# A change to a kernel

A Trainium2 kernel in Tile. Each change is traced through the code before it is run; then its result is given, and at the end why.

## The inputs

From the reference program:

~~~python
D_MODEL = 1024
BATCH = 1
SEQ = 256
DEPTH = 2
MLA_HEADS = 8
MLA_Q_RANK = 256
MLA_KV_RANK = 128
MLA_NOPE = 64
MLA_ROPE = 32
MLA_V = 64
MOBA_HEADS = 8
MOBA_HEAD_DIM = 64
MOBA_BLOCK = 256
MOBA_TOPK = 3
MOBA_Q_CHUNK = 32
RET_HEADS = 4
RET_QK_DIM = 64
RET_V_DIM = 128
RET_CHUNK = 128
RET_THETA = 10000.0
ROPE_THETA = 500000.0
PARTIAL_ROPE_DIV = 4
ATTN_Q_BLOCK = 128
D_FF = 4 * D_MODEL
NORM_EPS = 1e-6
GN_EPS = 1e-5
NEG_INF = -1e30
MOBA_W = MOBA_HEADS * MOBA_HEAD_DIM
RET_QK_W = RET_HEADS * RET_QK_DIM
RET_V_W = RET_HEADS * RET_V_DIM
MLA_OUT_W = MLA_HEADS * MLA_V
IN_SPLIT_SIZES = (MLA_Q_RANK, MLA_KV_RANK, MLA_ROPE,
                  MOBA_W, MOBA_W, MOBA_W,
                  RET_QK_W, RET_QK_W, RET_V_W, RET_V_W,
                  D_MODEL, D_MODEL, D_MODEL)
IN_COLS = sum(IN_SPLIT_SIZES)
IN_SPLIT_IDX = tuple(int(i) for i in np.cumsum(IN_SPLIT_SIZES)[:-1])
kernel_name = "hybrid_mla_moba_retention_block"
_drawn_inputs = setup_inputs
def setup_inputs(seed: int = 0) -> dict:
    key = jax.random.key(seed)
    ks = jax.random.split(key, 18)
    def dense(k, shape):
        return jax.random.normal(k, shape, jnp.float32) * (shape[-2] ** -0.5)
    def gain(k, shape):
        return 1.0 + 0.02 * jax.random.normal(k, shape, jnp.float32)
    L = DEPTH
    return {
        "x": jax.random.normal(ks[0], (BATCH, SEQ, D_MODEL), jnp.float32),
        "attn_norm": gain(ks[1], (L, D_MODEL)),
        "w_in": dense(ks[2], (L, D_MODEL, IN_COLS)),
        "mla_q_norm": gain(ks[3], (L, MLA_Q_RANK)),
        "mla_kv_norm": gain(ks[4], (L, MLA_KV_RANK)),
        "mla_w_q_up": dense(ks[5], (L, MLA_Q_RANK, MLA_HEADS * (MLA_NOPE + MLA_ROPE))),
        "mla_w_kv_up": dense(ks[6], (L, MLA_KV_RANK, MLA_HEADS * (MLA_NOPE + MLA_V))),
        "ret_gn_w": gain(ks[7], (L, RET_V_W)),
        "ret_gn_b": 0.02 * jax.random.normal(ks[8], (L, RET_V_W), jnp.float32),
        "w_branch_mla": dense(ks[9], (L, MLA_OUT_W, D_MODEL)),
        "w_branch_moba": dense(ks[10], (L, MOBA_W, D_MODEL)),
        "w_branch_ret": dense(ks[11], (L, RET_V_W, D_MODEL)),
        "w_out": dense(ks[12], (L, D_MODEL, D_MODEL)),
        "mlp_norm": gain(ks[13], (L, D_MODEL)),
        "w_mlp_up": dense(ks[14], (L, D_MODEL, D_FF)),
        "w_mlp_down": dense(ks[15], (L, D_FF, D_MODEL)),
        "final_norm": gain(ks[16], (D_MODEL,)),
    }
def setup_inputs(seed=0):
    import zlib
    import numpy as np
    out = dict(_drawn_inputs(seed))
    spreads = {}
    factors = {'attn_norm': 2.888,
     'mla_q_norm': 8.0,
     'mla_kv_norm': 8.0,
     'ret_gn_w': 6.8,
     'ret_gn_b': 7.147,
     'final_norm': 8.154,
     'mlp_norm': 5.223}
    for name, (base, spread) in spreads.items():
        noise = np.random.default_rng([zlib.crc32(name.encode()), seed]).standard_normal(out[name].shape)
        drawn = base * np.exp(spread * noise) if base else spread * noise
        out[name] = __import__('jax').numpy.asarray(drawn.astype(out[name].dtype))
    for name, factor in factors.items():
        out[name] = (out[name] * factor).astype(out[name].dtype)
    return out
~~~

## The kernel

This version passes the check below.

~~~python
from contextlib import ExitStack
import concourse.bass as bass
import concourse.tile as tile
from concourse import mybir
from concourse._compat import with_exitstack
F32 = mybir.dt.float32
F32R = mybir.dt.float32r
AF = mybir.ActivationFunctionType
ALU = mybir.AluOpType
AX = mybir.AxisListType
P = 128
D = 1024
S = 256
NT = S // P
L = 2
KD = D // P
DFF = 4096
NF = DFF // P
EPS = 1e-6
GN_EPS = 1e-5
NEG_INF = -1e30
MLA_H, MLA_QR, MLA_KVR, NOPE, ROPE, VD = 8, 256, 128, 64, 32, 64
QKD = NOPE + ROPE
MB_H, MB_D = 8, 64
RT_H, RT_K, RT_V = 4, 64, 128
C_MLA = range(0, 416)
C_MQ, C_MK, C_MV = range(416, 928), range(928, 1440), range(1440, 1952)
C_RQK, C_RV, C_RG = range(1952, 2464), range(2464, 2976), 2976
C_GMLA, C_GMOBA, C_GRET = 3488, 4512, 5536
C_QNOPE = [QKD * h + i for h in range(MLA_H) for i in range(NOPE)]
C_QROPE = [
    QKD * h + NOPE + 16 * half + i for p in range(0, MLA_H, 2) for half in range(2) for h in (p, p + 1) for i in range(16)
]
C_KV = [P * h + o + i for o in (0, NOPE) for h in range(MLA_H) for i in range(64)]
def weight_plan():
    plan = []
    def block(key, name, kt, cols, per):
        for j in range(0, kt, per):
            plan.append(((*key, j // per), name, (j, per), cols))
    def span(c, n):
        return range(c, c + n)
    for l in range(L):
        block((l, "b0"), "w_in", KD, C_MLA, 2)
        block((l, "mq"), "w_in", KD, C_MQ, 2)
        block((l, "mk"), "w_in", KD, C_MK, 2)
        block((l, "qrope"), "mla_w_q_up", 2, C_QROPE, 2)
        block((l, "qnope"), "mla_w_q_up", 2, C_QNOPE, 2)
        block((l, "kvup"), "mla_w_kv_up", 1, C_KV, 1)
        block((l, "mv"), "w_in", KD, C_MV, 2)
        for n in range(KD):
            block((l, "gmla", n), "w_in", KD, span(C_GMLA + P * n, P), KD)
        for n in range(KD):
            block((l, "gmoba", n), "w_in", KD, span(C_GMOBA + P * n, P), KD)
        for j in range(4):
            block((l, "bmla", j), "w_branch_mla", 4, span(2 * P * j, 2 * P), 4)
        block((l, "rqk"), "w_in", KD, C_RQK, 2)
        block((l, "rv"), "w_in", KD, C_RV, 2)
        for n in range(4):
            block((l, "rg", n), "w_in", KD, span(C_RG + P * n, P), KD)
        for j in range(4):
            block((l, "bmoba", j), "w_branch_moba", 4, span(2 * P * j, 2 * P), 4)
        for n in range(KD):
            block((l, "gret", n), "w_in", KD, span(C_GRET + P * n, P), KD)
        for j in range(4):
            block((l, "bret", j), "w_branch_ret", 4, span(2 * P * j, 2 * P), 4)
        for n in range(KD):
            block((l, "wout", n), "w_out", KD, span(P * n, P), KD)
        for f in range(NF + 1):
            if f < NF:
                block((l, "up", f), "w_mlp_up", KD, span(P * f, P), KD)
            if f > 0:
                plan.append(((l, "down", f - 1, 0), "w_mlp_down", (f - 1, 1), range(D)))
    at, offset = {}, 0
    for key, name, (j, n), cols in plan:
        at[key] = (offset, n, len(cols))
        offset += P * n * len(cols)
    return plan, at, offset
K_ID = 0
K_MASK = K_ID + P
K_DEC = K_MASK + 2 * P
K_COS_MLA = K_DEC + RT_H * 3 * P
K_SIN_MLA = K_COS_MLA + NT * 32
K_COS_MB = K_SIN_MLA + NT * 32
K_SIN_MB = K_COS_MB + NT * 8
K_COS_RT = K_SIN_MB + NT * 8
K_SIN_RT = K_COS_RT + NT * 32
K_END = K_SIN_RT + NT * 32
G_ATT, G_MLP, G_FIN = 0, L * KD, 2 * L * KD
G_CQ = G_FIN + KD
G_GN = G_CQ + L * 3
G_END = G_GN + L * 2 * RT_H
@with_exitstack
def trunk(ctx: ExitStack, tc: tile.TileContext, x, wts, consts, gains, out):
    nc = tc.nc
    _, where, _ = weight_plan()
    cp = ctx.enter_context(tc.tile_pool(name="cp", bufs=1))
    wp = ctx.enter_context(tc.tile_pool(name="wp", bufs=1))
    sb = ctx.enter_context(tc.tile_pool(name="sb", bufs=1))
    ps = ctx.enter_context(tc.tile_pool(name="ps", bufs=1, space=bass.MemoryType.PSUM))
    X = [cp.tile([P, 2, S], F32, name=f"x{i}") for i in range(KD // 2)]
    K = cp.tile([P, K_END], F32, name="K")
    G = cp.tile([P, G_END], F32, name="G")
    nc.scalar.dma_start(G, gains)
    ident = K[:, K_ID : K_ID + P]
    mask = K[:, K_MASK : K_MASK + 2 * P]
    neghalf = cp.tile([P, 8], F32, name="neghalf")
    nc.gpsimd.memset(neghalf, -0.5)
    ones = cp.tile([P, 8], F32, name="ones")
    nc.gpsimd.memset(ones, 1.0)
    zf = cp.tile([1, P], F32, name="zf")
    nc.gpsimd.memset(zf, 0.0)
    zero = cp.tile([1, P], F32R, name="zero")
    nc.vector.tensor_copy(zero, zf)
    krx = [cp.tile([P, P], F32, name=f"krx{t}") for t in range(NT)]
    for t in range(NT):
        nc.gpsimd.memset(krx[t], 0.0)
    def load_w(*key):
        offset, n, c = where[key]
        sz = n * c
        raw = wp.tile([P, 1024], F32, name="raw", bufs=4)
        nc.sync.dma_start(
            raw[:, :sz], bass.AP(tensor=wts.tensor, offset=wts.offset + offset, ap=[[sz, P], [1, sz]])
        )
        hi = wp.tile([P, 1024], F32R, name="whi", bufs=6)
        lo = wp.tile([P, 1024], F32R, name="wlo", bufs=6)
        nc.scalar.activation(hi[:, :sz], raw[:, :sz], AF.Copy)
        nc.vector.tensor_sub(lo[:, :sz], raw[:, :sz], hi[:, :sz].bitcast(F32))
        return (
            hi[:, :sz].rearrange("p (k c) -> p k c", k=n),
            lo[:, :sz].rearrange("p (k c) -> p k c", k=n),
        )
    def acc_tile(name="acc"):
        return ps.tile([P, 512], F32, name=name, tag="acc", bufs=4)
    def misc_tile(name="misc"):
        return ps.tile([P, 512], F32, name=name, tag="misc", bufs=4)
    def w2k(name):
        return sb.tile([P, 512], F32, name=name, tag="w2k", bufs=W2K)
    def t4(name):
        return sb.tile([P, 4, S], F32R, name=name, tag="t4", bufs=T4)
    def three(o, ah, al, bh, bl, start, stop):
        nc.tensor.matmul(o, ah, bh, start=start, stop=False)
        nc.tensor.matmul(o, ah, bl, start=False, stop=False)
        nc.tensor.matmul(o, al, bh, start=False, stop=stop)
    def gain(c):
        return G[:, c : c + 1]
    def halves(tile_):
        return tile_.rearrange("p (two s) -> p two s", two=2)
    def small(name):
        return sb.tile([P, 8], F32, name=name, tag="st", bufs=12)
    def split(src, hi, lo, scale):
        nc.scalar.activation(hi, src, AF.Copy, scale=scale)
        nc.vector.scalar_tensor_tensor(lo, src, scale, hi.bitcast(F32), op0=ALU.mult, op1=ALU.subtract)
    def split_plain(src, hi, lo):
        nc.scalar.activation(hi, src, AF.Copy)
        nc.vector.tensor_sub(lo, src, hi.bitcast(F32))
    def chunk(n):
        return X[n // 2][:, n % 2, :]
    class Normed:
        def __init__(self, g0):
            self.g0 = g0
            self.hi = [t4(f"xh{i}") for i in range(2)]
            self.lo = [t4(f"xl{i}") for i in range(2)]
            self.sum = sb.tile([P, S], F32, name="sqsum", bufs=1)
        def take(self, n):
            x_n = chunk(n)
            split(x_n, self.hi[n // 4][:, n % 4, :], self.lo[n // 4][:, n % 4, :], gain(self.g0 + n))
            if n == 0:
                nc.gpsimd.tensor_mul(self.sum, x_n, x_n)
            else:
                sq = sb.tile([P, S], F32, name="xsq", bufs=2)
                nc.gpsimd.tensor_mul(sq, x_n, x_n)
                nc.gpsimd.tensor_add(self.sum, self.sum, sq)
        def k(self, k):
            return self.hi[k // 4][:, k % 4, :], self.lo[k // 4][:, k % 4, :]
        def stats(self):
            pt = misc_tile("pss")
            for t in range(NT):
                nc.tensor.matmul(pt[:, t : t + 1], self.sum[:, P * t : P * t + P], ones[:, 0:1], start=True, stop=True)
            self.r = inv_rms(pt)
            self.col = [self.r[:, t : t + 1] for t in range(NT)]
        def stats_row(self):
            pb = along_free(self.r)
            self.row = sb.tile([P, S], F32, name="rrow", bufs=2)
            nc.scalar.activation(self.row, pb, AF.Copy)
    def inv_rms(pt):
        v = small("ms")
        nc.vector.tensor_scalar(v[:, 0:NT], pt[:, 0:NT], 1.0 / D, EPS, op0=ALU.mult, op1=ALU.add)
        nc.gpsimd.tensor_tensor(v[:, NT : 2 * NT], v[:, 0:NT], neghalf[:, 0:NT], op=ALU.pow)
        return v[:, NT : 2 * NT]
    def along_free(r):
        pb = misc_tile("prb")
        for t in range(NT):
            nc.tensor.transpose(pb[:, P * t : P * t + P], r[:, t : t + 1].to_broadcast([P, P]), ident)
        return pb[:, 0:S]
    def project(l, key, xn, n, done=None, before=None):
        accs = []
        def unit(j):
            if j == 0:
                accs.extend(acc_tile() for _ in range(NT))
            if before:
                before(j)
            wh, wl = load_w(l, key, j)
            for kk in range(2):
                k = 2 * j + kk
                ah, al = xn.k(k)
                for t in range(NT):
                    sl = slice(P * t, P * t + P)
                    three(accs[t][:, :n], ah[:, sl], al[:, sl], wh[:, kk, :], wl[:, kk, :], k == 0, k == KD - 1)
            if j == 3:
                done(accs)
        for j in range(KD // 2):
            prog.append(((key, j), lambda j=j: unit(j)))
    def project_t(l, key, n, xn, o):
        wh, wl = load_w(l, key, n, 0)
        for k in range(KD):
            xh, xl = xn.k(k)
            three(o, wh[:, k, :], wl[:, k, :], xh, xl, k == 0, k == KD - 1)
    def rope(xv, c0, s0, t, n, h, w=None):
        w = w or n
        cos = K[:, c0 + t * w : c0 + t * w + n][:, None, None, :].to_broadcast([P, h, 2, n])
        sin = K[:, s0 + t * w : s0 + t * w + n][:, None, None, :].to_broadcast([P, h, 2, n])
        a = sb.tile([P, 512], F32, name="ropea", bufs=1)
        b = sb.tile([P, 512], F32, name="ropeb", bufs=1)
        av = a[:, : 2 * h * n].rearrange("p (h two n) -> p h two n", h=h, two=2)
        bv = b[:, : 2 * h * n].rearrange("p (h two n) -> p h two n", h=h, two=2)
        nc.vector.tensor_mul(av, xv, cos)
        nc.vector.tensor_mul(bv, xv, sin)
        nc.vector.tensor_sub(xv[:, :, 0, :], av[:, :, 0, :], bv[:, :, 1, :])
        nc.vector.tensor_add(xv[:, :, 1, :], av[:, :, 1, :], bv[:, :, 0, :])
    def attention_head(o, qT, kT, vs, scale):
        got = {}
        def scores():
            s_ps = misc_tile("ps_s")
            q, k = qT(), kT()
            nc.tensor.matmul(s_ps[:, 0:P], q[:, 0:P], k[:, 0:P], start=True, stop=True)
            nc.tensor.matmul(s_ps[:, P : 3 * P], q[:, P:S], k[:, 0:S], start=True, stop=True)
            p = sb.tile([P, 3 * P], F32, name="prob", bufs=3)
            m = small("smx")
            nc.vector.tensor_tensor_reduce(
                p[:, 0:P], s_ps[:, 0:P], mask[:, P : 2 * P], 1.0, NEG_INF, ALU.add, ALU.max, m[:, 0:1]
            )
            nc.vector.tensor_tensor_reduce(
                p[:, P : 3 * P], s_ps[:, P : 3 * P], mask, 1.0, NEG_INF, ALU.add, ALU.max, m[:, 1:2]
            )
            nc.vector.tensor_scalar(m[:, 2:4], m[:, 0:2], -scale, None, op0=ALU.mult)
            spans = ((0, P), (P, 3 * P))
            for i, (a, b) in enumerate(spans):
                nc.scalar.activation(
                    p[:, a:b], p[:, a:b], AF.Exp, bias=m[:, 2 + i : 3 + i], scale=scale, accum_out=m[:, 4 + i : 5 + i]
                )
            nc.vector.reciprocal(m[:, 6:8], m[:, 4:6])
            for i, (a, b) in enumerate(spans):
                nc.vector.tensor_scalar(p[:, a:b], p[:, a:b], m[:, 6 + i : 7 + i], None, op0=ALU.mult)
            got["p"] = p
        def turn():
            pt = misc_tile("ps_pt")
            for i, src in enumerate((0, P, 2 * P)):
                nc.tensor.transpose(pt[:, P * i : P * i + P], got["p"][:, src : src + P], ident)
            pT = sb.tile([P, 3 * P], F32, name="probT", bufs=2)
            nc.scalar.activation(pT, pt[:, : 3 * P], AF.Copy)
            got["pT"] = pT
        def values():
            dst, v, pT = o(), vs(), got["pT"]
            nc.tensor.matmul(dst, v[0], pT[:, 0:S], start=True, stop=False)
            nc.tensor.matmul(dst[:, P:S], v[1], pT[:, S : 3 * P], start=False, stop=True)
        return scores, turn, values
    def attention(oT, qT, kT, vs, scale, first):
        o_ps = {}
        def o_of(h):
            if h % 2 == 0:
                o_ps[h // 2] = misc_tile("po")
            return o_ps[h // 2][64 * (h % 2) : 64 * (h % 2) + 64, 0:S]
        def out(h):
            i = h // 2
            split_plain(o_ps[i][:, 0:S], oT[0][:, i, :], oT[1][:, i, :])
        for h in range(8):
            steps = attention_head(
                lambda h=h: o_of(h), lambda h=h: qT(h), lambda h=h: kT(h), lambda h=h: vs(h), scale
            )
            for lag, step in zip((0, 2, 3), steps):
                at(first + h + lag, step)
            if h % 2:
                at(first + h + 3, lambda h=h: out(h))
    def gates(l, key, xn):
        th = []
        acc = []
        def unit(n):
            if n % 2 == 0:
                acc.append(acc_tile())
            project_t(l, key, n, xn, acc[-1][:, S * (n % 2) : S * (n % 2) + S])
            if n % 2:
                z = w2k("th")
                nc.vector.tensor_mul(halves(z), halves(acc[-1]), xn.row[:, None, :].to_broadcast([P, 2, S]))
                nc.scalar.activation(z, z, AF.Tanh, scale=0.5)
                th.append(z)
        for n in range(KD):
            prog.append(((key, n), lambda n=n: unit(n)))
        return th
    def branch(l, key, oT, th, merged, mT=None):
        def unit(j):
            acc = acc_tile()
            wh, wl = load_w(l, key, j, 0)
            for i in range(2):
                cs = slice(P * i, P * i + P)
                for k in range(4):
                    three(
                        acc[:, S * i : S * i + S], wh[:, k, cs], wl[:, k, cs], oT[0][:, k, :], oT[1][:, k, :], k == 0, k == 3
                    )
            if len(merged) <= j:
                m = w2k("merged")
                merged.append(m)
                nc.vector.scalar_tensor_tensor(m, th[j], 1.0, acc, op0=ALU.add, op1=ALU.mult)
            else:
                nc.vector.scalar_tensor_tensor(th[j], th[j], 1.0, acc, op0=ALU.add, op1=ALU.mult)
                nc.vector.tensor_add(merged[j], merged[j], th[j])
            if mT is not None:
                if not mT:
                    mT.extend(([t4("mTh0"), t4("mTh1")], [t4("mTl0"), t4("mTl1")]))
                hi, lo = (o[j // 2][:, 2 * (j % 2) : 2 * (j % 2) + 2, :].rearrange("p k s -> p (k s)") for o in mT)
                split_plain(merged[j], hi, lo)
        for j in range(4):
            prog.append(((key, j), lambda j=j: unit(j)))
    prog, steps = [], {}
    def at(slot, step):
        steps.setdefault(slot, []).append(step)
    def slot(key, j):
        return [k for k, _ in prog].index((key, j))
    def run():
        for i, (_, unit) in enumerate(prog):
            unit()
            for step in steps.get(i, ()):
                step()
        prog.clear()
        steps.clear()
    def layer(l, xn, before):
        c0 = []
        c, mla, mqkv, rqkv = {}, {}, {}, {}
        def b0_done(accs):
            if l == 0:
                nc.sync.dma_start(K, consts)
            xn.stats()
            for t in range(NT):
                ct = w2k("c0")
                c0.append(ct)
                nc.scalar.activation(ct[:, :416], accs[t][:, :416], AF.Copy, scale=xn.col[t])
                m = small("ssc")
                junk = sb.tile([P, S], F32, name="junk", tag="xsq", bufs=2)
                nc.scalar.activation(junk, ct[:, 0:MLA_QR], AF.Square, accum_out=m[:, 0:1])
                nc.scalar.activation(junk[:, :MLA_KVR], ct[:, MLA_QR : MLA_QR + MLA_KVR], AF.Square, accum_out=m[:, 1:2])
                nc.vector.tensor_scalar(m[:, 2:3], m[:, 0:1], 1.0 / MLA_QR, EPS, op0=ALU.mult, op1=ALU.add)
                nc.vector.tensor_scalar(m[:, 3:4], m[:, 1:2], 1.0 / MLA_KVR, EPS, op0=ALU.mult, op1=ALU.add)
                nc.gpsimd.tensor_tensor(m[:, 4:6], m[:, 2:4], neghalf[:, 0:2], op=ALU.pow)
                nc.vector.tensor_scalar(ct[:, 0:MLA_QR], ct[:, 0:MLA_QR], m[:, 4:5], None, op0=ALU.mult)
                kv = ct[:, MLA_QR : MLA_QR + MLA_KVR]
                nc.vector.tensor_scalar(kv, kv, m[:, 5:6], None, op0=ALU.mult)
                kr = ct[:, 384:416].rearrange("p (h two n) -> p h two n", h=1, two=2)
                rope(kr, K_COS_MLA, K_SIN_MLA, t, 16, 1, 32)
                for i in range(2):
                    dst = krx[t][:, 64 * (1 - i) : 64 * (1 - i) + 64].rearrange("p (two n) -> p two n", two=2)
                    nc.vector.tensor_copy(dst[:, :, 16 * i : 16 * i + 16], kr[:, 0, :, :])
        project(l, "b0", xn, 416, b0_done, before)
        def moba_done(key):
            def done(accs):
                dst = mqkv[key] = [w2k(key) for _ in range(NT)]
                for t in range(NT):
                    nc.scalar.activation(dst[t], accs[t], AF.Copy, scale=xn.col[t])
                    if key != "mv":
                        xv = dst[t].rearrange("p (h d) -> p h d", h=MB_H)[:, :, 0:16]
                        rope(xv.rearrange("p h (two n) -> p h two n", two=2), K_COS_MB, K_SIN_MB, t, 8, MB_H)
            return done
        project(l, "mq", xn, 512, moba_done("mq"))
        at(slot("mq", 1), xn.stats_row)
        project(l, "mk", xn, 512, moba_done("mk"))
        def c_turn():
            c["h"], c["l"] = t4("cTh"), t4("cTl")
            mla["Q"] = sb.tile([P, MLA_H, S], F32, name="Q", bufs=1)
            KK = mla["K"] = sb.tile([P, MLA_H, S], F32, name="KK", bufs=1)
            mla["v"] = [w2k("vml") for _ in range(NT)]
            pts = [misc_tile("pct") for _ in range(2)]
            for k in range(3):
                pt = pts[k // 2][:, (k % 2) * S : (k % 2) * S + S]
                for t in range(NT):
                    nc.tensor.transpose(pt[:, P * t : P * t + P], c0[t][:, P * k : P * k + P], ident)
            pkr = pts[1][:, S : 2 * S]
            for t in range(NT):
                nc.tensor.transpose(pkr[:, P * t : P * t + P], krx[t], ident)
            for k in range(3):
                pt = pts[k // 2][:, (k % 2) * S : (k % 2) * S + S]
                split(pt, c["h"][:, k, :], c["l"][:, k, :], gain(G_CQ + 3 * l + k))
            krT = sb.tile([P, S], F32, name="krT", bufs=1)
            nc.scalar.activation(krT, pkr, AF.Copy)
            nc.vector.tensor_copy(KK[0:64, 1::2, :], krT[0:64, None, :].to_broadcast([64, 4, S]))
            nc.vector.tensor_copy(KK[64:P, 0::2, :], krT[64:P, None, :].to_broadcast([64, 4, S]))
        at(slot("mk", 1), c_turn)
        def nope(dst, w, ks):
            for b in range(2):
                acc = acc_tile()
                for i in range(2):
                    cs = slice(P * (2 * b + i), P * (2 * b + i) + P)
                    for j, k in enumerate(ks):
                        three(
                            acc[:, S * i : S * i + S], w[0][:, j, cs], w[1][:, j, cs], c["h"][:, k, :], c["l"][:, k, :],
                            j == 0, j == len(ks) - 1,
                        )
                nc.scalar.activation(dst[0:64, 4 * b : 4 * b + 4 : 2, :], halves(acc)[0:64], AF.Copy)
                nc.scalar.activation(dst[64:P, 4 * b + 1 : 4 * b + 4 : 2, :], halves(acc)[64:P], AF.Copy)
        def qrope():
            wh, wl = load_w(l, "qrope", 0)
            qr = mla["qr"] = halves(w2k("qr"))
            for t in range(NT):
                acc = acc_tile()
                sl = slice(P * t, P * t + P)
                for k in range(2):
                    three(acc[:, :S], c["h"][:, k, sl], c["l"][:, k, sl], wh[:, k, :], wl[:, k, :], k == 0, k == 1)
                nc.scalar.activation(qr[:, t, :], acc[:, :S], AF.Copy)
                rope(qr[:, t, :].rearrange("p (h two n) -> p h two n", h=4, two=2), K_COS_MLA, K_SIN_MLA, t, 32, 4)
        def qnope():
            nope(mla["Q"], load_w(l, "qnope", 0), (0, 1))
        def kvup():
            wh, wl = load_w(l, "kvup", 0)
            nope(mla["K"], (wh[:, :, 0:512], wl[:, :, 0:512]), (2,))
            for t in range(NT):
                acc = acc_tile()
                sl = slice(P * t, P * t + P)
                three(acc, c["h"][:, 2, sl], c["l"][:, 2, sl], wh[:, 0, 512:1024], wl[:, 0, 512:1024], True, True)
                nc.scalar.activation(mla["v"][t], acc, AF.Copy)
        def qr_turn():
            pq = misc_tile("pqr")
            for i in range(2):
                for t in range(NT):
                    nc.tensor.transpose(
                        pq[:, (2 * i + t) * P : (2 * i + t + 1) * P], mla["qr"][:, t, P * i : P * i + P], ident
                    )
            for b in range(2):
                src = halves(pq)[64 * b : 64 * b + 64]
                nc.vector.tensor_copy(mla["Q"][64:P, 2 * b :: 4, :], src)
                nc.vector.tensor_copy(mla["Q"][0:64, 2 * b + 1 :: 4, :], src)
        prog.append((("qrope", 0), qrope))
        prog.append((("qnope", 0), qnope))
        prog.append((("kvup", 0), kvup))
        project(l, "mv", xn, 512, moba_done("mv"))
        at(slot("mv", 0), qr_turn)
        omlaT, omobaT, oretT = [], [], []
        th_mla = gates(l, "gmla", xn)
        first = slot("mv", 1)
        at(first, lambda: omlaT.extend((t4("omlah"), t4("omlal"))))
        attention(
            omlaT, lambda h: mla["Q"][:, h, :], lambda h: mla["K"][:, h, :],
            lambda h: [v[:, VD * h : VD * h + VD] for v in mla["v"]], QKD**-0.5, first,
        )
        th_moba = gates(l, "gmoba", xn)
        merged, mT = [], []
        branch(l, "bmla", omlaT, th_mla, merged)
        first = slot("gmla", 6)
        at(first, lambda: omobaT.extend((t4("omobah"), t4("omobal"))))
        qkT = {}
        def moba_turn(i):
            pt = misc_tile("pqk")
            for a, key in enumerate(("mq", "mk")):
                for t in range(NT):
                    nc.tensor.transpose(
                        pt[:, (2 * a + t) * P : (2 * a + t + 1) * P], mqkv[key][t][:, P * i : P * i + P], ident
                    )
            qkT[i] = sb.tile([P, 2, S], F32, name="mobaT", tag="qkT", bufs=3)
            nc.vector.tensor_copy(qkT[i].rearrange("p j s -> p (j s)"), pt)
        for i in range(4):
            at(first + 2 * i - 1, lambda i=i: moba_turn(i))
        attention(
            omobaT,
            lambda h: qkT[h // 2][64 * (h % 2) : 64 * (h % 2) + 64, 0, :],
            lambda h: qkT[h // 2][64 * (h % 2) : 64 * (h % 2) + 64, 1, :],
            lambda h: [v[:, 64 * h : 64 * h + 64] for v in mqkv["mv"]], MB_D**-0.5, first,
        )
        def ret_done(key):
            def done(accs):
                dst = rqkv[key] = [w2k(key) for _ in range(NT)]
                for t in range(NT):
                    nc.scalar.activation(dst[t], accs[t], AF.Copy, scale=xn.col[t])
                    if key == "rqk":
                        xv = dst[t].rearrange("p (h two n) -> p h two n", h=2 * RT_H, two=2)
                        rope(xv, K_COS_RT, K_SIN_RT, t, 32, 2 * RT_H)
            return done
        rT, or_ps, aT, rg, oret = [], [], {}, [], []
        def ret_turn(a):
            pt = misc_tile("prt")
            for i in range(2):
                for t in range(NT):
                    nc.tensor.transpose(
                        pt[:, (2 * i + t) * P : (2 * i + t + 1) * P],
                        rqkv["rqk"][t][:, 256 * a + P * i : 256 * a + P * i + P], ident,
                    )
            dst = sb.tile([P, 2, S], F32, name="retT", tag="qkT", bufs=3)
            nc.vector.tensor_copy(dst.rearrange("p j s -> p (j s)"), pt)
            rT.append(dst)
        def ret_scores(h):
            i, pb = h // 2, 64 * (h % 2)
            qT, kT = rT[0][pb : pb + 64, i, :], rT[1][pb : pb + 64, i, :]
            s_ps = misc_tile("ps_r")
            nc.tensor.matmul(s_ps[:, 0:S], kT[:, 0:P], qT, start=True, stop=True)
            nc.tensor.matmul(s_ps[:, S : 3 * P], kT[:, P:S], qT[:, P:S], start=True, stop=True)
            aT[h] = sb.tile([P, 3 * P], F32, name="retA", tag="prob", bufs=3)
            nc.vector.tensor_mul(aT[h], s_ps[:, : 3 * P], K[:, K_DEC + 384 * h : K_DEC + 384 * h + 384])
        def ret_values(h):
            if h == 0:
                or_ps.extend(misc_tile("por") for _ in range(NT))
            rv, cs = rqkv["rv"], slice(RT_V * h, RT_V * h + RT_V)
            nc.tensor.matmul(or_ps[0][:, cs], aT[h][:, 0:P], rv[0][:, cs], start=True, stop=True)
            nc.tensor.matmul(or_ps[1][:, cs], aT[h][:, P:S], rv[0][:, cs], start=True, stop=False)
            nc.tensor.matmul(or_ps[1][:, cs], aT[h][:, S : 3 * P], rv[1][:, cs], start=False, stop=True)
        def group_norm():
            for t in range(NT):
                o = w2k("oret")
                oret.append(o)
                st = sb.tile([P, RT_H, 6], F32, name="gst", bufs=2)
                mv = sb.tile([P, RT_H, 2], F32, name="gmv", bufs=2)
                ve = small("gve")
                for h in range(RT_H):
                    nc.vector.bn_stats(st[:, h, :], or_ps[t][:, RT_V * h : RT_V * h + RT_V])
                    nc.vector.bn_aggr(mv[:, h, :], st[:, h, :])
                nc.vector.tensor_scalar(ve[:, 0:RT_H], mv[:, :, 1], GN_EPS, None, op0=ALU.add)
                nc.gpsimd.tensor_tensor(ve[:, RT_H : 2 * RT_H], ve[:, 0:RT_H], neghalf[:, 0:RT_H], op=ALU.pow)
                for h in range(RT_H):
                    cs = slice(RT_V * h, RT_V * h + RT_V)
                    nc.vector.tensor_scalar(
                        o[:, cs], or_ps[t][:, cs], mv[:, h, 0:1], ve[:, RT_H + h : RT_H + h + 1],
                        op0=ALU.subtract, op1=ALU.mult,
                    )
        def oret_turn(i):
            if i == 0:
                oretT.extend((t4("oreth"), t4("oretl")))
            pt = misc_tile("pot")
            y = w2k("oy")
            for kk in range(2):
                k = 2 * i + kk
                cs = slice(S * kk, S * kk + S)
                for t in range(NT):
                    nc.tensor.transpose(
                        pt[:, (2 * kk + t) * P : (2 * kk + t + 1) * P], oret[t][:, P * k : P * k + P], ident
                    )
                g = G_GN + 2 * RT_H * l + k
                nc.vector.tensor_scalar(y[:, cs], pt[:, cs], gain(g), gain(g + RT_H), op0=ALU.mult, op1=ALU.add)
            nc.vector.scalar_tensor_tensor(y, y, 0.5, rg[i], op0=ALU.mult, op1=ALU.mult)
            split_plain(y, *(o[:, 2 * i : 2 * i + 2, :].rearrange("p k s -> p (k s)") for o in oretT))
        project(l, "rqk", xn, 512, ret_done("rqk"))
        project(l, "rv", xn, 512, ret_done("rv"))
        rg_acc = []
        def rg_unit(n):
            if n % 2 == 0:
                rg_acc.append(acc_tile())
            acc = rg_acc[-1]
            project_t(l, "rg", n, xn, acc[:, S * (n % 2) : S * (n % 2) + S])
            if n % 2:
                z, th = w2k("rg"), w2k("tg")
                nc.vector.tensor_mul(halves(z), halves(acc), xn.row[:, None, :].to_broadcast([P, 2, S]))
                nc.scalar.activation(th, z, AF.Tanh, scale=0.5)
                nc.vector.scalar_tensor_tensor(z, th, 1.0, z, op0=ALU.add, op1=ALU.mult)
                rg.append(z)
        for n in range(RT_H):
            prog.append((("rg", n), lambda n=n: rg_unit(n)))
        branch(l, "bmoba", omobaT, th_moba, merged)
        th_ret = gates(l, "gret", xn)
        branch(l, "bret", oretT, th_ret, merged, mT)
        for a in range(2):
            at(slot("rv", 1 + a), lambda a=a: ret_turn(a))
        for h in range(RT_H):
            at(slot("rg", 0) + h, lambda h=h: ret_scores(h))
            at(slot("rg", 1) + h, lambda h=h: ret_values(h))
        at(slot("bmoba", 1), group_norm)
        for i in range(2):
            at(slot("gret", 0) + i, lambda i=i: oret_turn(i))
        xm = []
        def out_part(w, acc, ks):
            for k in ks:
                mh, ml = (o[k // 4][:, k % 4, :] for o in mT)
                three(acc[:, :S], w[0][:, k, :], w[1][:, k, :], mh, ml, k == 0, k == KD - 1)
        def out_done(n, acc):
            nc.vector.scalar_tensor_tensor(chunk(n), acc[:, :S], 0.5, chunk(n), op0=ALU.mult, op1=ALU.add)
            xm[0].take(n)
        def wout(n):
            w, acc = load_w(l, "wout", n, 0), acc_tile()
            out_part(w, acc, range(KD))
            out_done(n, acc)
        def wout_first():
            xm.append(Normed(G_MLP + KD * l))
            two = [(load_w(l, "wout", n, 0), acc_tile()) for n in range(2)]
            for ks in (range(6), range(6, KD)):
                for w, acc in two:
                    out_part(w, acc, ks)
            for n in range(2):
                out_done(n, two[n][1])
        prog.append((("wout", 0), wout_first))
        for n in range(2, KD):
            prog.append((("wout", n), lambda n=n: wout(n)))
        run()
        xm = xm[0]
        accs = [acc_tile() for _ in range(4)]
        def up(f):
            u = misc_tile("pup")
            project_t(l, "up", f, xm, u[:, 0:S])
            if f == 0:
                xm.stats()
                xm.stats_row()
            r = sb.tile([P, S], F32, name="relu", bufs=2)
            nc.vector.scalar_tensor_tensor(r, u[:, 0:S], 0.0, xm.row, op0=ALU.max, op1=ALU.mult)
            s = sb.tile([P, S], F32, name="sq", bufs=2)
            nc.scalar.activation(s, r, AF.Square)
            hi = sb.tile([P, S], F32R, name="sqh", bufs=LAST + 1)
            lo = sb.tile([P, S], F32R, name="sql", bufs=LAST + 1)
            split_plain(s, hi, lo)
            return hi, lo
        def down(w, h2, n, stop):
            cs = slice(P * n, P * n + P)
            o = accs[n // 2][:, S * (n % 2) : S * (n % 2) + S]
            three(o, w[0][:, 0, cs], w[1][:, 0, cs], *h2, False, stop and n % 2 == 1)
        h2 = {}
        for f in range(NF):
            h2[f] = up(f)
            if f == 1:
                for a in accs:
                    nc.tensor.matmul(a, zero, zero[:, 0:1].to_broadcast([1, 512]), start=True, stop=False)
            if 0 < f < NF - LAST + 1:
                w = load_w(l, "down", f - 1, 0)
                for n in range(KD):
                    down(w, h2[f - 1], n, False)
        ws = [load_w(l, "down", f, 0) for f in range(NF - LAST, NF)]
        last = l == L - 1
        xn = None if last else Normed(G_ATT + KD * (l + 1))
        pt = [misc_tile("pfs") for _ in range(NT)] if last else None
        for n in range(KD):
            for i in range(LAST):
                down(ws[i], h2[NF - LAST + i], n, i == LAST - 1)
            if n % 2 == 0:
                continue
            for m in (n - 1, n):
                nc.vector.tensor_add(chunk(m), chunk(m), accs[n // 2][:, S * (m % 2) : S * (m % 2) + S])
                if not last:
                    xn.take(m)
                else:
                    sq = sb.tile([P, S], F32, name="fsq", tag="xsq", bufs=2)
                    nc.scalar.activation(sq, chunk(m), AF.Square)
                    for t in range(NT):
                        nc.tensor.matmul(
                            pt[t][:, 0:1], sq[:, P * t : P * t + P], ones[:, 0:1], start=m == 0, stop=m == KD - 1
                        )
        return xn or pt
    def first_x(j):
        nc.sync.dma_start(X[j], x[:, 2 * j : 2 * j + 2, :])
        for n in (2 * j, 2 * j + 1):
            xn.take(n)
    xn = Normed(G_ATT)
    for l in range(L):
        xn = layer(l, xn, first_x if l == 0 else None)
    v = small("msf")
    for t in range(NT):
        nc.vector.tensor_scalar(v[:, t : t + 1], xn[t][:, 0:1], 1.0 / D, EPS, op0=ALU.mult, op1=ALU.add)
    nc.gpsimd.tensor_tensor(v[:, NT : 2 * NT], v[:, 0:NT], neghalf[:, 0:NT], op=ALU.pow)
    row = along_free(v[:, NT : 2 * NT])
    for n in range(KD):
        if n % 2 == 0:
            y = halves(w2k("y"))
        nc.vector.scalar_tensor_tensor(y[:, n % 2, :], chunk(n), gain(G_FIN + n), row, op0=ALU.mult, op1=ALU.mult)
        if n % 2:
            nc.sync.dma_start(out[:, n - 1 : n + 1, :], y)
W2K = 17
T4 = 9
LAST = 2
def constants():
    import numpy as np
    f = np.float32
    K = np.zeros((P, K_END), f)
    i = np.arange(P)
    K[:, K_ID : K_ID + P] = np.eye(P, dtype=f)
    K[:, K_MASK + P : K_MASK + 2 * P] = np.where(i[None, :] <= i[:, None], 0.0, NEG_INF)
    for h in range(RT_H):
        lg = np.log(1.0 - 2.0 ** (-5.0 - h))
        diff = np.arange(S)[None, :] - i[:, None]
        dec = np.where(diff >= 0, np.exp(lg * np.maximum(diff, 0)), 0.0) * RT_K**-0.5
        K[:, K_DEC + 384 * h : K_DEC + 384 * h + S] = dec
        K[:, K_DEC + 384 * h + S : K_DEC + 384 * h + 384] = dec[:, :P]
    for c, s, dim, theta in (
        (K_COS_MLA, K_SIN_MLA, ROPE, 500000.0),
        (K_COS_MB, K_SIN_MB, MB_D // 4, 500000.0),
        (K_COS_RT, K_SIN_RT, RT_K, 10000.0),
    ):
        n = dim // 2
        inv = f(1.0) / (f(theta) ** (np.arange(0, dim, 2, dtype=f) / f(dim)))
        ang = np.arange(S, dtype=f)[:, None] * inv[None, :].astype(f)
        two = 2 if c == K_COS_MLA else 1
        w = two * n
        for t in range(NT):
            K[:, c + t * w : c + t * w + w] = np.tile(np.cos(ang[P * t : P * t + P]), two)
            K[:, s + t * w : s + t * w + w] = np.tile(np.sin(ang[P * t : P * t + P]), two)
    return K
def kernel(**inputs):
    import numpy as np
    import concourse.bacc as bacc
    from concourse.bass_utils import run_bass_kernel_spmd as run
    a = {k: np.ascontiguousarray(v) for k, v in inputs.items()}
    assert a["x"].shape == (1, S, D) and a["w_in"].shape == (L, D, 6560)
    plan, _, total = weight_plan()
    wts = np.empty(total, np.float32)
    at = 0
    for key, name, (j, n), cols in plan:
        w = a[name][key[0]][P * j : P * (j + n)]
        w = w[:, cols.start : cols.stop] if isinstance(cols, range) else w[:, cols]
        u = w.reshape(n, P, len(cols)).transpose(1, 0, 2)
        wts[at : at + u.size] = u.reshape(-1)
        at += u.size
    gains = np.empty((P, G_END), np.float32)
    for l in range(L):
        gains[:, G_ATT + KD * l : G_ATT + KD * l + KD] = a["attn_norm"][l].reshape(KD, P).T
        gains[:, G_MLP + KD * l : G_MLP + KD * l + KD] = a["mlp_norm"][l].reshape(KD, P).T
        gains[:, G_CQ + 3 * l : G_CQ + 3 * l + 2] = a["mla_q_norm"][l].reshape(2, P).T
        gains[:, G_CQ + 3 * l + 2] = a["mla_kv_norm"][l]
        for i, name in enumerate(("ret_gn_w", "ret_gn_b")):
            c = G_GN + (2 * l + i) * RT_H
            gains[:, c : c + RT_H] = a[name][l].reshape(RT_H, P).T
    gains[:, G_FIN : G_FIN + KD] = a["final_norm"].reshape(KD, P).T
    arrays = {
        "x": np.ascontiguousarray(a["x"].reshape(S, KD, P).transpose(2, 1, 0)),
        "wts": wts,
        "consts": constants(),
        "gains": gains,
    }
    nc = bacc.Bacc("TRN2", target_bir_lowering=False, num_devices=1)
    args = [nc.dram_tensor(n, v.shape, mybir.dt.from_np(v.dtype), kind="ExternalInput").ap() for n, v in arrays.items()]
    args.append(nc.dram_tensor("y", (P, KD, S), F32, kind="ExternalOutput").ap())
    with tile.TileContext(nc, schedule_with_timeline_sim=True) as tc:
        trunk(tc, *args)
    r = run(nc, [arrays], core_ids=[0])
    return np.ascontiguousarray(r.results[0]["y"].transpose(2, 1, 0)).reshape(1, S, D)
~~~

## The check

Each version is built for the chip and then run in the instruction-level simulator with its race detector on. The run must end, and the outputs must be finite and agree with the reference within bounds. A version can fail by a data race, a semaphore race, a deadlock, NaN or inf, wrong values, a read of memory that it has not written, or a refusal by the build. The simulator fills memory that was never written with NaN and refuses most reads of bytes that still belong to an earlier tile. Tile gives a tile its slot at its first write; tiles of one tag take their slots in the order in which the code first writes them, while other ready work may be reordered; a deadlock over slots is found when the kernel is built.

## Change 1, to the kernel above

~~~diff
--- before.py
+++ after.py
@@ -16,6 +16,7 @@
 KD = D // P
 DFF = 4096
 NF = DFF // P
+LAG = 2
 EPS = 1e-6
 GN_EPS = 1e-5
 NEG_INF = -1e30
@@ -32,6 +33,8 @@
     QKD * h + NOPE + 16 * half + i for p in range(0, MLA_H, 2) for half in range(2) for h in (p, p + 1) for i in range(16)
 ]
 C_KV = [P * h + o + i for o in (0, NOPE) for h in range(MLA_H) for i in range(64)]
+def per_b0(l):
+    return 2 if l else 1
 def weight_plan():
     plan = []
     def block(key, name, kt, cols, per):
@@ -40,7 +43,7 @@
     def span(c, n):
         return range(c, c + n)
     for l in range(L):
-        block((l, "b0"), "w_in", KD, C_MLA, 2)
+        block((l, "b0"), "w_in", KD, C_MLA, per_b0(l))
         block((l, "mq"), "w_in", KD, C_MQ, 2)
         block((l, "mk"), "w_in", KD, C_MK, 2)
         block((l, "qrope"), "mla_w_q_up", 2, C_QROPE, 2)
@@ -65,11 +68,11 @@
             block((l, "bret", j), "w_branch_ret", 4, span(2 * P * j, 2 * P), 4)
         for n in range(KD):
             block((l, "wout", n), "w_out", KD, span(P * n, P), KD)
-        for f in range(NF + 1):
+        for f in range(NF + LAG):
             if f < NF:
                 block((l, "up", f), "w_mlp_up", KD, span(P * f, P), KD)
-            if f > 0:
-                plan.append(((l, "down", f - 1, 0), "w_mlp_down", (f - 1, 1), range(D)))
+            if f >= LAG:
+                plan.append(((l, "down", f - LAG, 0), "w_mlp_down", (f - LAG, 1), range(D)))
     at, offset = {}, 0
     for key, name, (j, n), cols in plan:
         at[key] = (offset, n, len(cols))
@@ -77,14 +80,14 @@
     return plan, at, offset
 K_ID = 0
 K_MASK = K_ID + P
-K_DEC = K_MASK + 2 * P
-K_COS_MLA = K_DEC + RT_H * 3 * P
+K_COS_MLA = K_MASK + 2 * P
 K_SIN_MLA = K_COS_MLA + NT * 32
 K_COS_MB = K_SIN_MLA + NT * 32
 K_SIN_MB = K_COS_MB + NT * 8
 K_COS_RT = K_SIN_MB + NT * 8
 K_SIN_RT = K_COS_RT + NT * 32
-K_END = K_SIN_RT + NT * 32
+K_DEC = K_SIN_RT + NT * 32
+K_END = K_DEC + RT_H * 3 * P
 G_ATT, G_MLP, G_FIN = 0, L * KD, 2 * L * KD
 G_CQ = G_FIN + KD
 G_GN = G_CQ + L * 3
@@ -98,7 +101,8 @@
     sb = ctx.enter_context(tc.tile_pool(name="sb", bufs=1))
     ps = ctx.enter_context(tc.tile_pool(name="ps", bufs=1, space=bass.MemoryType.PSUM))
     X = [cp.tile([P, 2, S], F32, name=f"x{i}") for i in range(KD // 2)]
-    K = cp.tile([P, K_END], F32, name="K")
+    K = cp.tile([P, K_DEC], F32, name="K")
+    DEC = cp.tile([P, K_END - K_DEC], F32, name="DEC")
     G = cp.tile([P, G_END], F32, name="G")
     nc.scalar.dma_start(G, gains)
     ident = K[:, K_ID : K_ID + P]
@@ -194,21 +198,22 @@
         return pb[:, 0:S]
     def project(l, key, xn, n, done=None, before=None):
         accs = []
+        per = where[l, key, 0][1]
         def unit(j):
             if j == 0:
                 accs.extend(acc_tile() for _ in range(NT))
             if before:
                 before(j)
             wh, wl = load_w(l, key, j)
-            for kk in range(2):
-                k = 2 * j + kk
+            for kk in range(per):
+                k = per * j + kk
                 ah, al = xn.k(k)
                 for t in range(NT):
                     sl = slice(P * t, P * t + P)
                     three(accs[t][:, :n], ah[:, sl], al[:, sl], wh[:, kk, :], wl[:, kk, :], k == 0, k == KD - 1)
-            if j == 3:
+            if per * (j + 1) == KD:
                 done(accs)
-        for j in range(KD // 2):
+        for j in range(KD // per):
             prog.append(((key, j), lambda j=j: unit(j)))
     def project_t(l, key, n, xn, o):
         wh, wl = load_w(l, key, n, 0)
@@ -320,6 +325,11 @@
                 split_plain(merged[j], hi, lo)
         for j in range(4):
             prog.append(((key, j), lambda j=j: unit(j)))
+    warm = cp.tile([1, 8], F32, name="warm")
+    nc.scalar.activation(warm, zf[:, 0:8], AF.Exp)
+    pw = misc_tile("warm")
+    for i in range(WARM):
+        nc.tensor.matmul(pw, zero, zero[:, 0:1].to_broadcast([1, 512]), start=True, stop=True)
     prog, steps = [], {}
     def at(slot, step):
         steps.setdefault(slot, []).append(step)
@@ -335,9 +345,11 @@
     def layer(l, xn, before):
         c0 = []
         c, mla, mqkv, rqkv = {}, {}, {}, {}
-        def b0_done(accs):
+        b0 = []
+        def c_norms():
+            accs = b0
             if l == 0:
-                nc.sync.dma_start(K, consts)
+                nc.sync.dma_start(K, consts[:, :K_DEC])
             xn.stats()
             for t in range(NT):
                 ct = w2k("c0")
@@ -358,7 +370,7 @@
                 for i in range(2):
                     dst = krx[t][:, 64 * (1 - i) : 64 * (1 - i) + 64].rearrange("p (two n) -> p two n", two=2)
                     nc.vector.tensor_copy(dst[:, :, 16 * i : 16 * i + 16], kr[:, 0, :, :])
-        project(l, "b0", xn, 416, b0_done, before)
+        project(l, "b0", xn, 416, b0.extend, before)
         def moba_done(key):
             def done(accs):
                 dst = mqkv[key] = [w2k(key) for _ in range(NT)]
@@ -369,7 +381,10 @@
                         rope(xv.rearrange("p h (two n) -> p h two n", two=2), K_COS_MB, K_SIN_MB, t, 8, MB_H)
             return done
         project(l, "mq", xn, 512, moba_done("mq"))
+        at(slot("mq", 0), c_norms)
         at(slot("mq", 1), xn.stats_row)
+        if l == 0:
+            at(slot("mq", 3), lambda: nc.sync.dma_start(DEC, consts[:, K_DEC:]))
         project(l, "mk", xn, 512, moba_done("mk"))
         def c_turn():
             c["h"], c["l"] = t4("cTh"), t4("cTl")
@@ -408,7 +423,7 @@
             wh, wl = load_w(l, "qrope", 0)
             qr = mla["qr"] = halves(w2k("qr"))
             for t in range(NT):
-                acc = acc_tile()
+                acc = misc_tile()
                 sl = slice(P * t, P * t + P)
                 for k in range(2):
                     three(acc[:, :S], c["h"][:, k, sl], c["l"][:, k, sl], wh[:, k, :], wl[:, k, :], k == 0, k == 1)
@@ -499,7 +514,7 @@
             nc.tensor.matmul(s_ps[:, 0:S], kT[:, 0:P], qT, start=True, stop=True)
             nc.tensor.matmul(s_ps[:, S : 3 * P], kT[:, P:S], qT[:, P:S], start=True, stop=True)
             aT[h] = sb.tile([P, 3 * P], F32, name="retA", tag="prob", bufs=3)
-            nc.vector.tensor_mul(aT[h], s_ps[:, : 3 * P], K[:, K_DEC + 384 * h : K_DEC + 384 * h + 384])
+            nc.vector.tensor_mul(aT[h], s_ps[:, : 3 * P], DEC[:, 384 * h : 384 * h + 384])
         def ret_values(h):
             if h == 0:
                 or_ps.extend(misc_tile("por") for _ in range(NT))
@@ -597,15 +612,14 @@
         def up(f):
             u = misc_tile("pup")
             project_t(l, "up", f, xm, u[:, 0:S])
-            if f == 0:
-                xm.stats()
-                xm.stats_row()
+            return u
+        def squared_relu(u):
             r = sb.tile([P, S], F32, name="relu", bufs=2)
             nc.vector.scalar_tensor_tensor(r, u[:, 0:S], 0.0, xm.row, op0=ALU.max, op1=ALU.mult)
             s = sb.tile([P, S], F32, name="sq", bufs=2)
             nc.scalar.activation(s, r, AF.Square)
-            hi = sb.tile([P, S], F32R, name="sqh", bufs=LAST + 1)
-            lo = sb.tile([P, S], F32R, name="sql", bufs=LAST + 1)
+            hi = sb.tile([P, S], F32R, name="sqh", bufs=LAG + 2)
+            lo = sb.tile([P, S], F32R, name="sql", bufs=LAG + 2)
             split_plain(s, hi, lo)
             return hi, lo
         def down(w, h2, n, stop):
@@ -613,40 +627,43 @@
             o = accs[n // 2][:, S * (n % 2) : S * (n % 2) + S]
             three(o, w[0][:, 0, cs], w[1][:, 0, cs], *h2, False, stop and n % 2 == 1)
         h2 = {}
+        first = [up(f) for f in range(LAG)]
+        xm.stats()
+        xm.stats_row()
+        for a in accs:
+            nc.tensor.matmul(a, zero, zero[:, 0:1].to_broadcast([1, 512]), start=True, stop=False)
         for f in range(NF):
-            h2[f] = up(f)
-            if f == 1:
-                for a in accs:
-                    nc.tensor.matmul(a, zero, zero[:, 0:1].to_broadcast([1, 512]), start=True, stop=False)
-            if 0 < f < NF - LAST + 1:
-                w = load_w(l, "down", f - 1, 0)
+            h2[f] = squared_relu(first[f] if f < LAG else up(f))
+            if f >= LAG:
+                w = load_w(l, "down", f - LAG, 0)
                 for n in range(KD):
-                    down(w, h2[f - 1], n, False)
-        ws = [load_w(l, "down", f, 0) for f in range(NF - LAST, NF)]
+                    down(w, h2[f - LAG], n, False)
+        ws = [load_w(l, "down", f, 0) for f in range(NF - LAG, NF)]
         last = l == L - 1
         xn = None if last else Normed(G_ATT + KD * (l + 1))
         pt = [misc_tile("pfs") for _ in range(NT)] if last else None
         for n in range(KD):
-            for i in range(LAST):
-                down(ws[i], h2[NF - LAST + i], n, i == LAST - 1)
+            for i in range(LAG):
+                down(ws[i], h2[NF - LAG + i], n, i == LAG - 1)
             if n % 2 == 0:
                 continue
             for m in (n - 1, n):
                 nc.vector.tensor_add(chunk(m), chunk(m), accs[n // 2][:, S * (m % 2) : S * (m % 2) + S])
                 if not last:
                     xn.take(m)
-                else:
-                    sq = sb.tile([P, S], F32, name="fsq", tag="xsq", bufs=2)
-                    nc.scalar.activation(sq, chunk(m), AF.Square)
+            if last:
+                sq = halves(w2k("fsq"))
+                nc.scalar.activation(sq, X[n // 2], AF.Square)
+                for m in (n - 1, n):
                     for t in range(NT):
                         nc.tensor.matmul(
-                            pt[t][:, 0:1], sq[:, P * t : P * t + P], ones[:, 0:1], start=m == 0, stop=m == KD - 1
+                            pt[t][:, 0:1], sq[:, m % 2, P * t : P * t + P], ones[:, 0:1], start=m == 0, stop=m == KD - 1
                         )
+                    nc.scalar.activation(chunk(m), chunk(m), AF.Copy, scale=gain(G_FIN + m))
         return xn or pt
-    def first_x(j):
-        nc.sync.dma_start(X[j], x[:, 2 * j : 2 * j + 2, :])
-        for n in (2 * j, 2 * j + 1):
-            xn.take(n)
+    def first_x(n):
+        nc.sync.dma_start(chunk(n), x[:, n, :])
+        xn.take(n)
     xn = Normed(G_ATT)
     for l in range(L):
         xn = layer(l, xn, first_x if l == 0 else None)
@@ -655,15 +672,16 @@
         nc.vector.tensor_scalar(v[:, t : t + 1], xn[t][:, 0:1], 1.0 / D, EPS, op0=ALU.mult, op1=ALU.add)
     nc.gpsimd.tensor_tensor(v[:, NT : 2 * NT], v[:, 0:NT], neghalf[:, 0:NT], op=ALU.pow)
     row = along_free(v[:, NT : 2 * NT])
-    for n in range(KD):
-        if n % 2 == 0:
-            y = halves(w2k("y"))
-        nc.vector.scalar_tensor_tensor(y[:, n % 2, :], chunk(n), gain(G_FIN + n), row, op0=ALU.mult, op1=ALU.mult)
-        if n % 2:
-            nc.sync.dma_start(out[:, n - 1 : n + 1, :], y)
+    row_sb = sb.tile([P, S], F32, name="rrow", bufs=2)
+    nc.scalar.activation(row_sb, row, AF.Copy)
+    for i in (3, 0, 1, 2):
+        y = halves(w2k("y"))
+        eng, r = (nc.gpsimd, row_sb) if i == 3 else (nc.vector, row)
+        eng.tensor_mul(y, X[i], r[:, None, :].to_broadcast([P, 2, S]))
+        nc.sync.dma_start(out[:, 2 * i : 2 * i + 2, :], y)
 W2K = 17
+WARM = 9
 T4 = 9
-LAST = 2
 def constants():
     import numpy as np
     f = np.float32
~~~

### Trace

1. The hunks, in order.
 - `LAG = 2` replaces `LAST`.
 - `per_b0` splits layer 0's b0 weights into 8 blocks of one k-tile.
 - The plan's down blocks lag by 2.
 - `K_DEC` moves to the end of the constants; K becomes [P, K_DEC] and a new tile DEC takes the rest.
 - `project` takes `per` from `where`.
 - `warm` (cp) and a misc PSUM tile with 9 matmuls are new.
 - `b0_done` becomes `c_norms`, run after unit mq 0. DEC is loaded after mq 3.
 - `qrope` moves from acc to misc banks.
 - `ret_scores` reads DEC.
 - The MLP runs two ups, then stats, then the zeroing matmuls; down lags by 2; sqh and sql get 4 bufs.
 - The tail squares pairs into w2k and scales X in place by the final gain. `first_x` loads one chunk. The output loop runs 3, 0, 1, 2, with GpSimd on i = 3.

2. Names. Is any `LAST` left? Its uses were the sqh/sql bufs, the down guard, `ws` and the final loop; all four are rewritten. `WARM` is module level and read only at call time. `first` in the MLP reuses the local that held a slot number, but `at(first, ...)` and `attention(..., first)` took its value earlier, and no lambda captures it.

3. Weight blocks. For l = 0, `range(0, 8, 1)` gives keys (0,"b0",0..7), each with n = 1 and 416 columns. `per = where[l, key, 0][1]` is 1, so k = j, and `per * (j + 1) == KD` fires at j = 7. Layer 1 and the other keys have per = 2 and fire at j = 3. The host packs from the same plan, so the offsets agree. The down keys run f - LAG from 0 at f = 2 to 31 at f = 33; all 32 exist.

4. `first_x(n)` with n = j = 0..7 writes `chunk(n)` from `x[:, n, :]`, shape [P, S] on both sides, and then `take(n)`. It runs in `before(j)`, ahead of `xn.k(k)` for k = j. n = 0 starts `self.sum`, 7 is last. The closure's `xn` is still layer 0's object during that run. Every chunk is written before its read.

5. Constants. K_DEC = 128+256+64+64+16+16+64+64 = 672; K_END = 2208. `constants()` indexes by name, so host and device agree. `consts[:, :K_DEC]` is [P, 672], matching K; `consts[:, K_DEC:]` is [P, 1536], matching DEC. Head 3 reads columns 1152:1536, in bounds. Is K read before it is written? Its first readers in code order are `rope` in `c_norms`, after the DMA in that same function, and then `stats_row` (ident) after mq 1. DEC is loaded after mq 3 and read from slot rg 0 on. Tile orders both reads behind the DMA.

6. The moved `c_norms`. `project(..., b0.extend, before)` fills `b0` at the last b0 unit; `c_norms` runs after mq 0. At that point b0 holds 2 acc banks and mq takes 2, so all 4 are in use. mk 0 needs two more; the b0 readers are the ACT copies in `c_norms`, emitted before mk 0 and dependent only on the pss matmuls, which precede mk on TensorE. No cycle. In layer 1, b0 and mq need the four MLP accs, whose `tensor_add` readers come earlier. `xn.col` is made in `c_norms` and used by mq's done at mq 3, `self.r` by `stats_row` after mq 1. The order holds.

7. Warm block. `warm` [1, 8] takes Exp of `zf`, which the memset wrote. The matmul has the shape of the existing zeroing one: K = 1, M = 128, 512 fp32 columns, one bank. Nothing reads the tile; its slot is released after its last write, and the next misc user starts with start=True. `zero` is written by `tensor_copy` beforehand.

8. `qrope` on misc. Two misc tiles are taken after `c_turn`'s two pct tiles, whose readers (splits and the krT copy) are emitted already. Each is copied out by ACT straight away. `qr_turn` comes after mv 0. Four slots cover it.

9. MLP misc banks. `first` holds 2, pss and prb hold 2: exactly 4. f = 0 and f = 1 consume `first`; up(2) needs a fifth tile, whose slot comes from up(0), read by `squared_relu` at f = 0. That needs `xm.row`, made from prb already. No wait runs backwards. `xm.stats` follows all eight takes, which `run()` emits.

10. Accumulation. The zeroing matmul with start=True clears the has_written bits of its whole 2 KiB bank across the written quadrants and then sets them, as the Trainium skill's PSUM page states; every down then adds with start=False. The zeroing comes before the first down, at f = 2. Down f = 2..31 covers blocks 0..29; the end loop covers 30 and 31. All 32 are added once.

11. h2 slots: at f, h2[f], h2[f-1] and h2[f-2] are live, three of 4. At the end 30 and 31 are live.

12. Space, bytes per partition. cp: X 8192, K+DEC 8832, G 256, neghalf/ones/warm 96, zf and zero 1024, krx 1024 = 19424. wp: 14 x 4096 = 65536. sb: w2k 34816, t4 36864, sqsum 1024, xsq 2048, rrow 2048, st 384, rope pair 4096, prob 4608, probT 3072, Q and KK 16384, krT 1024, qkT 6144, gst and gmv 256, relu and sq 4096, sqh and sql 8192 = 125056. Sum 210016, against about 208 KiB. It fits by about 2,800.

13. Tail. Is X scaled before it is squared? Square reads `X[n // 2]` after both adds; the Copy with the gain follows in code and Tile orders the overlap. Layer 1 is last, so nobody needs the unscaled X afterwards. The pfs matmuls read `sq`, not X. Output = x * gain * row, the same product as before. fsq and y take w2k slots when older tiles are dead.

14. Output. For i = 3, GpSimd reads X[3], `row_sb` and writes `y`, all SBUF; GpSimd cannot touch PSUM, and the copy into `row_sb` avoids that. VectorE has one PSUM input, `row`. ACT's copy and VectorE's reads share a bank; Tile serialises same-bank pairs of two engines within a tile. The `out` slices cover all 8 chunks.

15. No fault was found. The riskiest new access is the delayed read of the b0 banks with all four acc banks in use; `at(slot("mq", 0), c_norms)` closes it, ahead of mk 0. The space margin is the next concern. A pass is forecast.

Verdict before the run: it passes the check (chance of passing: 88 in 100).

### Result

The version passed the check.

## Why change 1 passed

A near version read memory that it had not written, or went out of bounds:

~~~text
RuntimeError: Attempt to read data for sbuf tensor K_71 (id: 10) accessed memory that's uninitialized
~~~

From that version to this one:

~~~diff
--- before.py
+++ after.py
@@ -346,5 +346,9 @@
         c0 = []
         c, mla, mqkv, rqkv = {}, {}, {}, {}
-        def b0_done(accs):
+        b0 = []
+        def c_norms():
+            accs = b0
+            if l == 0:
+                nc.sync.dma_start(K, consts[:, :K_DEC])
             xn.stats()
             for t in range(NT):
@@ -367,5 +371,5 @@
                     dst = krx[t][:, 64 * (1 - i) : 64 * (1 - i) + 64].rearrange("p (two n) -> p two n", two=2)
                     nc.vector.tensor_copy(dst[:, :, 16 * i : 16 * i + 16], kr[:, 0, :, :])
-        project(l, "b0", xn, 416, b0_done, before)
+        project(l, "b0", xn, 416, b0.extend, before)
         def moba_done(key):
             def done(accs):
@@ -378,7 +382,7 @@
             return done
         project(l, "mq", xn, 512, moba_done("mq"))
+        at(slot("mq", 0), c_norms)
         at(slot("mq", 1), xn.stats_row)
         if l == 0:
-            at(slot("mq", 0), lambda: nc.sync.dma_start(K, consts[:, :K_DEC]))
             at(slot("mq", 3), lambda: nc.sync.dma_start(DEC, consts[:, K_DEC:]))
         project(l, "mk", xn, 512, moba_done("mk"))
~~~

The change could most easily have broken at the first read of `K`. `rope(kr, K_COS_MLA, K_SIN_MLA, t, 16, 1, 32)` sits inside the b0 epilogue, so the load of `K` must be issued earlier in code order. Tile draws a read's dependency from the writes traced before it, so a later `dma_start` cannot feed it.

The passing version keeps `nc.sync.dma_start(K, consts[:, :K_DEC])` as the first instruction that `c_norms` issues, under `if l == 0`, and schedules the whole function with `at(slot("mq", 0), c_norms)`. Load and first read move together.

In the near version `b0_done` still ran as the done callback of `project(l, "b0", xn, 416, b0_done, before)`, at the last b0 unit, while the load was a step of its own after unit mq 0. The message, "sbuf tensor K_71 ... uninitialized", names the tensor but not the reader. The cos/sin reads in `rope` are the only `K` reads traced before that load.

The deciding rule, that a read must follow its write in traced order, comes from the code and the message. The effect on a chip was not run.

The trace in hindsight. The forecast was right. Step 5 decided it: it put the first readers of `K` "after the DMA in that same function". Step 15 instead ranked the b0 banks as the riskiest access.

Step 12 is false in "14 x 4096 = 65536": the bufs are 4 + 6 + 6 = 16, and 16 x 4096 = 65536, so the total 210016 and the margin stand.

Step 6 is false in "dependent only on the pss matmuls": the copies also read `accs[t]` and use `xn.col`, made by VectorE and GpSimd in `inv_rms`.

Step 9's "whose slot comes from up(0)" is a guess; the code does not show which slot is reused. The pass settles the open doubts on slots and space for the build.

To carry over. When an epilogue that reads a constant tile is moved or its load is moved to a scheduled step, check in code order that the load's `dma_start` is traced before the first read of that tile.
